# A change to a kernel

A Trainium2 kernel in Tile. Each change is traced through the code before it is run; then its result is given, and at the end why.

## The inputs

From the reference program:

~~~python
D_MODEL = 1024
BATCH = 1
SEQ = 512
DEPTH = 1
HEAD_DIM = 64
RWKV_HEADS = 8
RWKV_WIDTH = RWKV_HEADS * HEAD_DIM
ATT_Q_HEADS = 8
ATT_KV_HEADS = 2
ATT_GROUP = ATT_Q_HEADS // ATT_KV_HEADS
ATT_WIDTH = ATT_Q_HEADS * HEAD_DIM
KV_WIDTH = ATT_KV_HEADS * HEAD_DIM
WINDOW = 128
BLOCK = 128
DECAY_LORA = 32
ICLR_LORA = 32
GATE_LORA = 96
D_FF = 2816
N_BRANCH = 2
RMS_EPS = 1e-6
GN_EPS = 64e-5
RWKV_COLS = 3 * RWKV_WIDTH + DECAY_LORA + ICLR_LORA + GATE_LORA
ATT_COLS = ATT_WIDTH + 2 * KV_WIDTH
GATE_COLS = N_BRANCH * D_MODEL
IN_COLS = RWKV_COLS + ATT_COLS + GATE_COLS
kernel_name = "rwkv7_swa_sink_macaron_hybrid"
_first_inputs = setup_inputs
_narrow_inputs = setup_inputs
~~~

The reference program's inputs, by name, type and shape:

~~~text
x: float32 [1, 512, 1024]
ffn1_norm: float32 [1, 1024]
ffn1_w_gate: float32 [1, 1024, 2816]
ffn1_w_up: float32 [1, 1024, 2816]
ffn1_w_down: float32 [1, 2816, 1024]
mix_norm: float32 [1, 1024]
w_in: float32 [1, 1024, 4512]
rwkv_mu: float32 [1, 1696]
rwkv_w0: float32 [1, 512]
rwkv_w_lora_up: float32 [1, 32, 512]
rwkv_a0: float32 [1, 512]
rwkv_a_lora_up: float32 [1, 32, 512]
rwkv_g_lora_up: float32 [1, 96, 512]
rwkv_k_k: float32 [1, 512]
rwkv_k_a: float32 [1, 512]
rwkv_r_k: float32 [1, 8, 64]
rwkv_ln_w: float32 [1, 512]
rwkv_ln_b: float32 [1, 512]
attn_q_norm: float32 [1, 64]
attn_k_norm: float32 [1, 64]
attn_sinks: float32 [1, 8]
w_branch_rwkv: float32 [1, 512, 1024]
w_branch_attn: float32 [1, 512, 1024]
w_out: float32 [1, 1024, 1024]
ffn2_norm: float32 [1, 1024]
ffn2_w_gate: float32 [1, 1024, 2816]
ffn2_w_up: float32 [1, 1024, 2816]
ffn2_w_down: float32 [1, 2816, 1024]
final_norm: float32 [1, 1024]
~~~

## The kernel

This version passes the check below. Parts that the changes do not touch are left out, as marked.

~~~python
from contextlib import ExitStack, contextmanager
import concourse.bass as bass
import concourse.tile as tile
from concourse import mybir
from concourse._compat import with_exitstack
from concourse.masks import make_identity
F32 = mybir.dt.float32
F32R = mybir.dt.float32r
U8 = mybir.dt.uint8
AF = mybir.ActivationFunctionType
ALU = mybir.AluOpType
AX = mybir.AxisListType
P = 128
T = 512
RW = 512
D = 1024
KT = D // P
DFF = 2816
FT = DFF // P
HALVES = ((0, 12), (12, 10))
HD = 64
C = 64
NCH = T // C
NB = T // P
DECAY = 0.6065306597126334
RMS_EPS = 1e-6
GN_EPS = 64e-5
NEG = -1.0e30
TINY = 1.0e-24
COL_R, COL_K, COL_V, COL_L = 0, 512, 1024, 1536
COL_Q, COL_AK, COL_AV, COL_GR, COL_GA = 1696, 2208, 2336, 2464, 3488
WU = 512
WB = {"a": (4, 4, 4), "b": (3, 3, 3)}
ORDER = ("f0 k0 q0 f1 w0 q1 a0 f2 w1 q2 a1 f3 w2 q3 a2 w3 a3 " + " ".join(f"g{c}" for c in range(16))).split()
class InOrder:
    def __init__(self, tc, engine):
        self.tc, self.engine = tc, engine
    def __getattr__(self, name):
        f = getattr(self.engine, name)
        return lambda *a, **k: self.tc.keep_in_program_order(f(*a, **k))
@with_exitstack
def hybrid_layer_kernel(
    ctx: ExitStack,
    tc: tile.TileContext,
# ... lines 45 to 52 left out
):
    nc = tc.nc
    v, s, g, pe, dma = nc.vector, nc.scalar, nc.gpsimd, nc.tensor, nc.sync
    ALLP = slice(0, P)
    const = ctx.enter_context(tc.tile_pool(name="const", bufs=1))
    big = ctx.enter_context(tc.tile_pool(name="big", bufs=1))
    wpool = ctx.enter_context(tc.tile_pool(name="wpool", bufs=4))
    gp = ctx.enter_context(tc.tile_pool(name="gp", bufs=1))
    dram = ctx.enter_context(tc.tile_pool(name="dram", bufs=1, space=bass.MemoryType.DRAM))
    cur = {}
    ps = ctx.enter_context(tc.tile_pool(name="ps", bufs=4, space=bass.MemoryType.PSUM))
    def debug(name, ap):
        if dbg is not None and name in dbg:
            dma.dma_start(out=dbg[name], in_=ap)
    BUFS = {"g": 8, "t": 4, "hl": 4, "sm": 2, "fs": 2, "pt": 2, "AR": 2, "UV": 2, "GT": 2, "AF": 3, "GI": 1,
            "bv": 2, "qn": 2, "S": 3, "tb": 2, "gt": 1, "xt": 4, "P1": 1, "rq": 2, "rd": 2, "Z": 2, "YT": 2, "h": 24, "mg": 32, "o": 1}
    def slot(tag="g", shape=(P, T), dtype=F32, name=None):
        pool = gp if tag in ("g", "t", "hl", "sm", "fs", "gt") else cur["p"]
        return pool.tile(list(shape), dtype, tag=tag, name=name or tag, bufs=BUFS.get(tag, 1))
    @contextmanager
    def phase(name):
        with tc.tile_pool(name=name, bufs=1) as p_:
            cur["p"] = p_
            yield
    def psmm(st="a"):
        return ps.tile([P, T], F32, tag="mm" + st, name="mm", bufs=1)
    def pssm(st="a"):
        return ps.tile([P, T], F32, tag="sm" + st, name="sm", bufs=3)
    def load_raw(src, nk, nc_, st):
        raw = wpool.tile([P, WU], F32, tag="wr" + st, name="wr", bufs=WB[st][0])
        dma.dma_start(out=raw[:, :nk * nc_].rearrange("p (k c) -> p k c", c=nc_), in_=src)
        return raw
    def split_w(raw, nk, nc_, st):
        n = nk * nc_
        nb = WB[st]
        hi = wpool.tile([P, WU], F32R, tag="wh" + st, name="wh", bufs=nb[1])
        lo = wpool.tile([P, WU], F32R, tag="wl" + st, name="wl", bufs=nb[2])
        s.copy(out=hi[:, :n], in_=raw[:, :n])
        v.tensor_tensor(out=lo[:, :n], in0=raw[:, :n], in1=hi[:, :n].bitcast(F32), op=ALU.subtract)
        return (hi[:, :n].rearrange("p (k c) -> p k c", c=nc_),
                lo[:, :n].rearrange("p (k c) -> p k c", c=nc_))
    def load_cols(w, c0, ncols, k0=0, k1=KT, st="a", raws=None):
        r = []
        view = None if raws else w.rearrange("(k p) c -> p k c", p=P)
        step = WU // ncols
        for k in range(k0, k1, step):
            n = min(step, k1 - k)
            raw = raws.pop(0) if raws else load_raw(view[:, k:k + n, c0:c0 + ncols], n, ncols, st)
            hi, lo = split_w(raw, n, ncols, st)
            r += [(hi[:, i, :], lo[:, i, :]) for i in range(n)]
        return r
    def mm3(acc, lhs, rhs, first=True, last=True):
        n = len(lhs)
        for k in range(n):
            (ah, al), (bh, bl) = lhs[k], rhs[k]
            pe.matmul(acc, lhsT=ah, rhs=bh, start=(first and k == 0), stop=False)
            pe.matmul(acc, lhsT=ah, rhs=bl, start=False, stop=False)
            pe.matmul(acc, lhsT=al, rhs=bh, start=False, stop=(last and k == n - 1))
    def split(src, hi, lo):
        s.copy(out=hi, in_=src)
        v.tensor_tensor(out=lo, in0=src, in1=hi.bitcast(F32), op=ALU.subtract)
    ident = const.tile([P, P], F32, name="ident")
    make_identity(nc, ident)
    ones = const.tile([P, P], F32, name="ones")
    g.memset(ones, 1.0)
    bones = const.tile([P, P], F32, name="bones")
# ... lines 119 to 121 left out
    eps_rms = const.tile([P, 1], F32, name="eps_rms")
# ... lines 123 to 127 left out
    dma.dma_start(out=fn1[0:KT, :], in_=ffn1_norm[0].rearrange("(n p) -> n p", p=P))
    xtok = []
    first = {}
    def load_x(j):
        t_ = slot("xt", (P, NB, 2 * P))
        dma.dma_start(out=t_, in_=xv[:, :, j * 2 * P:(j + 1) * 2 * P])
        xtok.append(t_)
    def load_first(which, w, u, st):
        view = w.rearrange("(k p) c -> p k c", p=P)
        first.setdefault(which, []).append(load_raw(view[:, 4 * u:4 * u + 4, 0:P], 4, P, st))
# ... lines 138 to 147 left out
    fn1c = const.tile([P, KT], F32, name="fn1c")
    v.tensor_copy(out=fn1c, in_=vps[:, 0:KT])
    xT = [slot("g", name="xT") for k in range(KT)]
    x1d = dram.tile([D, T], F32, name="x1d")
    xh = [big.tile([P, T], F32R, name=f"xh{k}") for k in range(KT)]
    xl = [big.tile([P, T], F32R, name=f"xl{k}") for k in range(KT)]
    xhl = list(zip(xh, xl))
    rs = big.tile([P, T], F32, name="rs")
    def gain_split(k, src, gcol):
        a = s.activation(xh[k], src, AF.Copy, scale=gcol)
        return a, v.scalar_tensor_tensor(out=xl[k], in0=src, scalar=gcol, in1=xh[k].bitcast(F32),
                                         op0=ALU.mult, op1=ALU.subtract)
    ssq_acc = {}
    def ssq_add(k, src, e=None):
        sq = slot("t")
        s.activation(sq, src, AF.Square)
        if k == 0:
            ssq_acc["t"] = sq
        else:
            o = slot("t")
            e = e or (v if k in (1, 3, 5, 7) else g)
            e.tensor_tensor(out=o, in0=ssq_acc["t"], in1=sq, op=ALU.add)
            ssq_acc["t"] = o
    def newton(var, y0, o, tag="t", add=None):
        t_ = slot(tag)
        s.activation(t_, y0, AF.Square)
        if add is None:
            v.tensor_tensor(out=t_, in0=var, in1=t_, op=ALU.mult)
        else:
            v.scalar_tensor_tensor(out=t_, in0=var, scalar=add, in1=t_, op0=ALU.add, op1=ALU.mult)
        v.scalar_tensor_tensor(out=o, in0=t_, scalar=-3.0, in1=y0, op0=ALU.add, op1=ALU.mult)
    def rs_finish():
        p_ = pssm()
        pe.matmul(p_, lhsT=ones, rhs=ssq_acc["t"], start=True, stop=True)
        var = slot("t")
        s.activation(var, p_, AF.Identity, scale=1.0 / D, bias=eps_rms)
        y0 = slot("t")
        s.activation(y0, var, AF.Abs_reciprocal_sqrt)
        m_ = slot("t")
        newton(var, y0, m_)
        v.tensor_scalar(out=rs, in0=m_, scalar1=-0.5, scalar2=None, op0=ALU.mult)
# ... lines 189 to 191 left out
    def first_split(j):
        wgu[j] += load_cols(None, 0, P, 0, 4, st="ab"[j], raws=first["gu"[j]])
    def first_mm(k):
        for j in (0, 1):
            mm3(pgu[j], wgu[j][k:k + 1], xhl[k:k + 1], first=(k == 0), last=(k + 1 == KT))
    for k in range(KT):
        p_ = psmm("ab"[k % 2])
# ... lines 199 to 220 left out
    cen = const.tile([P, HD], F32, name="cen")
# ... lines 222 to 224 left out
    gmask = const.tile([P, 3, C], F32, name="gmask")
# ... lines 226 to 231 left out
    mcur = const.tile([P, P], F32, name="mcur")
# ... lines 233 to 235 left out
    pprev = const.tile([P, P], U8, name="pprev")
# ... lines 237 to 241 left out
    negs = const.tile([P, 1], F32, name="negs")
    g.memset(negs, NEG)
    smask = const.tile([P, NCH, C], F32, name="smask")
    g.memset(smask, 1.0)
    g.memset(smask[:, :, 0:1], 0.0)
    ctiny = const.tile([P, 1], F32, name="ctiny")
    g.memset(ctiny, -TINY)
    ctiny2 = const.tile([P, 1], F32, name="ctiny2")
    g.memset(ctiny2, TINY)
    eps_gn = const.tile([P, 1], F32, name="eps_gn")
# ... lines 252 to 256 left out
    def add_rows(name, ap, n):
        nonlocal pos
        g.dma_start(out=vin[pos:pos + n, 0:ap.shape[-1]], in_=ap)
        rows[name] = pos
        pos += n
# ... lines 262 to 274 left out
    NV = pos
    def ffn_h(wg, wu, f0, nf, ahead=None):
        hh = []
        for f in range(f0, f0 + nf):
# ... lines 279 to 297 left out
    for hi_, (f0, nf) in enumerate(HALVES):
        hh = ffn_h(ffn1_w_gate[0], ffn1_w_up[0], f0, nf, [pgu, nextw] if hi_ == 0 else None)
        if hi_ == 0:
# ... lines 301 to 303 left out
            vec = const.tile([P, NV], F32, name="vec")
            v.tensor_copy(out=vec, in_=vps[:, 0:NV])
            def col(name, i=0):
                return vec[:, rows[name] + i:rows[name] + i + 1]
            mu0 = rows["mu"]
            omu = const.tile([P, 14], F32, name="omu")
            v.tensor_scalar(out=omu, in0=vec[:, mu0:mu0 + 14], scalar1=-1.0, scalar2=1.0, op0=ALU.mult, op1=ALU.add)
            hkk = const.tile([P, 4], F32, name="hkk")
            v.tensor_scalar(out=hkk, in0=vec[:, rows["k_k"]:rows["k_k"] + 4], scalar1=0.5, scalar2=None, op0=ALU.mult)
            omka = const.tile([P, 4], F32, name="omka")
            v.tensor_scalar(out=omka, in0=vec[:, rows["k_a"]:rows["k_a"] + 4], scalar1=-1.0, scalar2=1.0,
                            op0=ALU.mult, op1=ALU.add)
            hlnw = const.tile([P, 4], F32, name="hlnw")
            v.tensor_scalar(out=hlnw, in0=vec[:, rows["ln_w"]:rows["ln_w"] + 4], scalar1=-0.5, scalar2=None, op0=ALU.mult)
            qkg = const.tile([P, 2], F32, name="qkg")
            v.tensor_tensor(out=qkg[:, 0:1], in0=col("qn"), in1=col("kn"), op=ALU.mult)
            v.tensor_scalar(out=qkg[:, 1:2], in0=qkg[:, 0:1], scalar1=-0.5 * HD ** -0.5, scalar2=None, op0=ALU.mult)
            sink = const.tile([P, 8], F32, name="sink")
# ... lines 322 to 336 left out
    win = w_in[0]
    def evac_shift(p_, mi, o, n=P):
        pt = slot("pt", (P, T + 4))
        g.memset(pt[:, 0:1], 0.0)
        v.tensor_tensor(out=pt[:n, 1:T + 1], in0=p_[:n], in1=rs[:n], op=ALU.mult)
        s.activation(o[:n], pt[:n, 1:T + 1], AF.Copy, scale=omu[:n, mi:mi + 1])
        v.scalar_tensor_tensor(out=o[:n], in0=pt[:n, 0:T], scalar=vec[:n, mu0 + mi:mu0 + mi + 1],
                               in1=o[:n], op0=ALU.mult, op1=ALU.add)
        return o
    mix1 = phase("mix1")
# ... lines 347 to 359 left out
    lod = dram.tile([3, RW, T], F32, name="lod")
    lw = load_cols(win, COL_L, 192)
    p0 = pssm()
    mm3(p0, [(a[:, 0:P], b[:, 0:P]) for a, b in lw], xhl)
    evac_shift(p0, 12, l0, HD)
    p1 = pssm("b")
    mm3(p1, [(a[:, HD:HD + P], b[:, HD:HD + P]) for a, b in lw], xhl)
    evac_shift(p1, 13, l1, 96)
    s.activation(l0[0:32], l0[0:32], AF.Tanh)
    s.activation(l1[0:96], l1[0:96], AF.Sigmoid)
    for i in range(4):
        cs = slice(i * P, (i + 1) * P)
        for kind, (w_, l_, k0, k1) in enumerate(((wlo, l0, 0, 32), (wlo, l0, 32, 64), (glo, l1, 0, 96))):
            pz = pssm()
            pe.matmul(pz, lhsT=w_[k0:k1, cs], rhs=l_[k0:k1], start=True, stop=True)
            o = slot("g")
            if kind == 2:
                s.copy(out=o, in_=pz)
            else:
                s.activation(o, pz, AF.Sigmoid, bias=col(("w0", "a0")[kind], i))
            dma.dma_start(out=lod[kind, cs, :], in_=o)
    ARs = [slot("AR", (P, NCH, 3, C)) for i in (0, 1)]
    for a_ in ARs:
        for h in (0, 1):
            hs = slice(h * HD, (h + 1) * HD)
            g.tensor_copy(out=a_[hs, :, 2, :],
                          in_=ident[hs, hs].unsqueeze(1).broadcast_to([HD, NCH, C]))
# ... lines 387 to 389 left out
    def lod_load(kind, i):
        o = slot("g")
        dma.dma_start(out=o, in_=lod[kind, i * P:(i + 1) * P, :])
        return o
    yd_ = dram.tile([D, T], F32, name="yd_")
    def prep(i, km, rm, vm):
        sg = lod_load(0, i)
        av = lod_load(1, i)
        AR = ARs[i % 2]
# ... lines 399 to 411 left out
        s.activation(E3, dc, AF.Exp, scale=DECAY)
        q = slot("hl", (P, NCH), name="qn")
        v.tensor_tensor(out=q[:, 0:NCH - 1], in0=eM[:, 1:NCH], in1=c3(E2)[:, 0:NCH - 1, C - 1], op=ALU.mult)
        sq = slot("t")
        s.activation(sq, km, AF.Square, scale=col("k_k", i))
        pss = pssm()
        pe.matmul(pss, lhsT=bones, rhs=sq, start=True, stop=True)
        var = slot("t")
        s.activation(var, pss, AF.Relu, bias=ctiny)
        y0 = slot("t")
        s.activation(y0, var, AF.Abs_reciprocal_sqrt, bias=ctiny2)
        m_ = slot("t")
        newton(var, y0, m_, add=TINY)
        nkk = slot("t")
        v.scalar_tensor_tensor(out=nkk, in0=km, scalar=hkk[:, i:i + 1], in1=m_, op0=ALU.mult, op1=ALU.mult)
        v.tensor_tensor(out=AR[:, :, 0, :], in0=c3(nkk), in1=c3(E1), op=ALU.mult)
        BK = slot("BK", (P, NCH, 3, C))
        v.scalar_tensor_tensor(out=nkk, in0=nkk, scalar=-1.0, in1=av, op0=ALU.mult, op1=ALU.mult)
        v.tensor_tensor(out=BK[:, :, 1, :], in0=c3(nkk), in1=c3(E3), op=ALU.mult)
        s.activation(av, av, AF.Identity, scale=col("k_a", i), bias=omka[:, i:i + 1])
        v.tensor_tensor(out=km, in0=km, in1=av, op=ALU.mult)
        v.tensor_tensor(out=BK[:, :, 0, :], in0=c3(km), in1=c3(E3), op=ALU.mult)
        s.copy(out=BK[:, :, 2, :], in_=BK[:, :, 0, :])
        v.tensor_tensor(out=AR[:, :, 1, :], in0=c3(rm), in1=c3(E2), op=ALU.mult)
        v.scalar_tensor_tensor(out=rm, in0=rm, scalar=col("r_k", i), in1=km, op0=ALU.mult, op1=ALU.mult)
        pb = pssm()
        pe.matmul(pb, lhsT=bones, rhs=rm, start=True, stop=True)
        bv = slot("bv")
        v.tensor_tensor(out=bv, in0=pb, in1=vm, op=ALU.mult)
        GT = slot("GT", (P, NCH, 2, 192))
        gm = gmask.rearrange("p a c -> p (a c)").unsqueeze(1).broadcast_to([P, 2, 192])
        for n in range(0, NCH, 2):
            for h, lo_ in ((0, 1), (1, 0)):
                hs = slice(h * HD, (h + 1) * HD)
                pg = pssm()[:, 0:384].rearrange("p (m c) -> p m c", m=2)
                for m in (0, 1):
                    pe.matmul(pg[:, m, :], lhsT=BK[hs, n + m, lo_:lo_ + 2, :], rhs=AR[hs, n + m, :, :],
                              start=True, stop=True)
                v.tensor_tensor(out=GT[:, n:n + 2, h, :], in0=pg, in1=gm, op=ALU.mult)
        pvv = pssm()
        for n in range(NCH):
            ns = slice(n * C, (n + 1) * C)
            pe.matmul(pvv[HD:P, ns], lhsT=vm[0:HD, ns], rhs=cen[0:HD, :], start=True, stop=True)
            pe.matmul(pvv[0:HD, ns], lhsT=vm[HD:P, ns], rhs=cen[HD:P, :], start=True, stop=True)
        UV = slot("UV", (P, NCH, 2, C))
        s.copy(out=UV[HD:P, :, 0, :], in_=c3(pvv)[HD:P])
        v.tensor_copy(out=UV[0:HD, :, 1, :], in_=c3(pvv)[0:HD])
        return dict(AR=AR, GT=GT, UV=UV, q=q, bv=bv)
    def blocks(t, b, i, j):
        base = t[:, i * b:(i + 1) * b, j * b:(j + 1) * b]
        ap = [list(q_) for q_ in base.ap]
        return bass.AP(tensor=base.tensor, offset=base.offset, ap=[ap[0], [2 * b * 17, 8 // b], ap[1], ap[2]])
    def bmm(o, a_, b_, pr, n, b):
        pv_ = pr[:, 0:n * b ** 3].rearrange("p (m s c u) -> p m s c u", m=n, s=b, c=b)
        sh = [HD, b, b, b]
        for m in range(n):
            v.tensor_tensor(out=pv_[:, m], in0=a_[:, m].unsqueeze(2).broadcast_to(sh),
                            in1=b_[:, m].rearrange("p u c -> p c u").unsqueeze(1).broadcast_to(sh), op=ALU.mult)
        v.tensor_reduce(out=o, in_=pv_, axis=AX.X, op=ALU.add)
    def solve(st):
        GT = st["GT"]
        GI = slot("GI", (P, NCH, C))
        g.memset(GI, 0.0)
        U = slot("U", (HD, 16, 16))
        Y = slot("Y", (HD, 16, 16))
        Yf = Y.rearrange("p s u -> p (s u)")
        Uf = U.rearrange("p s u -> p (s u)")
        g.memset(Y, 0.0)
        g.memset(Yf[:, 0:256:17], 1.0)
        ud = dram.tile([2, HD, NCH, HD], F32, name="ud", bufs=2)
        yd = dram.tile([HD, 16, 16], F32, name="yd", bufs=2)
        for h in (0, 1):
            dma.dma_start(out=ud[h], in_=GT[h * HD:(h + 1) * HD, :, h, 0:HD])
        bl = [(h, d) for h in (0, 1) for d in range(4)]
        for h, d in bl:
            p0 = h * 32 + d * 8
            dma.dma_start(out=U[p0:p0 + 8],
                          in_=ud[h, d * 16:(d + 1) * 16, :, d * 16:(d + 1) * 16].rearrange("s n u -> n s u"))
        v.tensor_copy(out=Yf[:, 1:256:34], in_=Uf[:, 1:256:34])
        for b in (2, 4, 8):
            pr = slot("pr", (HD, 512))
            V = slot("V", (HD, 64))[:, 0:8 * b].rearrange("p (m s c) -> p m s c", s=b, c=b)
            bmm(V, blocks(Y, b, 0, 0), blocks(U, b, 0, 1), pr, 8 // b, b)
            bmm(blocks(Y, b, 0, 1), V, blocks(Y, b, 1, 1), pr, 8 // b, b)
        dma.dma_start(out=yd, in_=Y)
        for h, d in bl:
            p0 = h * 32 + d * 8
            r0 = h * HD + d * 16
            dma.dma_start(out=GI[r0:r0 + 16, :, d * 16:(d + 1) * 16], in_=yd[p0:p0 + 8].rearrange("n s c -> s n c"))
        st["GI"] = GI
    def wkv(i, st):
        AR, GT, UV, GI, q = st["AR"], st["GT"], st["UV"], st["GI"], st["q"]
        HS = (slice(0, HD), slice(HD, P))
        OS = (slice(HD, P), slice(0, HD))
        YT = slot("YT", (P, NCH, C))
        v.transpose(YT, GI)
        half = lambda t, j: t.rearrange("p n (d e c) -> p n d e c", d=2, e=2)[:, :, :, j, :]
        YTh, GIh, P1 = half(YT, 0), half(GI, 1), P1s[0]
        p1 = pssm()[:, 0:256].rearrange("p (n d c) -> p n d c", d=2, c=16)
        for n in range(NCH):
            for h in (0, 1):
                pe.matmul(p1[HS[h], n], lhsT=GT[HS[h], n, h, 0:C], rhs=YTh[HS[h], n], start=True, stop=True)
        P1h = half(P1, 0)
        for d in (0, 1):
            s.copy(out=P1h[:, :, d, :], in_=p1[:, :, d, :])
        p2 = pssm()[:, 0:256].rearrange("p (n d c) -> p n d c", d=2, c=16)
        for n in range(NCH):
            for h in (0, 1):
                pe.matmul(p2[HS[h], n], lhsT=P1[HS[h], n, :], rhs=GIh[HS[h], n], start=True, stop=True)
        v.tensor_tensor(out=GIh, in0=p2, in1=GIh, op=ALU.add)
        Y1T = slot("YT")
        Y1Tv = Y1T[:, 0:256].rearrange("p (n c) -> p n c", c=32)
        v.transpose(Y1Tv[0:32], GI[0:32, :, 0:32])
        v.transpose(Y1Tv[64:96], GI[64:96, :, 0:32])
        p1 = pssm()
        for n in range(NCH):
            for h in (0, 1):
                r0 = h * HD
                pe.matmul(p1[r0:r0 + HD, n * 32:(n + 1) * 32], lhsT=GT[r0:r0 + 32, n, h, 0:64],
                          rhs=Y1Tv[r0:r0 + 32, n, :], start=True, stop=True)
        P1 = slot("YT")
        s.copy(out=P1[:, 0:256], in_=p1[:, 0:256])
        p2 = pssm()
        for n in range(NCH):
            for h in (0, 1):
                r0 = h * HD
                pe.matmul(p2[r0:r0 + 32, n * 32:(n + 1) * 32], lhsT=P1[r0 + 32:r0 + HD, n * 32:(n + 1) * 32],
                          rhs=GI[r0 + 32:r0 + HD, n, 32:64], start=True, stop=True)
        p2v = p2[:, 0:256].rearrange("p (n c) -> p n c", c=32)
        v.tensor_copy(out=GI[0:32, :, 32:64], in_=p2v[0:32])
        s.copy(out=GI[64:96, :, 32:64], in_=p2v[64:96])
        Ah = slot("t")
        Ahv = Ah.rearrange("p (n c) -> p n c", c=C)
        AWs = [slot("AF", (P, 4, 2, C), name="AW") for _ in (0, 1)]
        pw = pssm().rearrange("p (n c) -> p n c", c=C)
        for n in range(NCH):
            for h in (0, 1):
                pe.matmul(pw[HS[h], n, :], lhsT=AR[HS[h], n, 0, :], rhs=ident[HS[h], HS[h]], start=True, stop=True)
        for m in (0, 1):
            s.copy(out=AWs[m][:, :, 0, :], in_=pw[:, 4 * m:4 * m + 4])
        pw = pssm().rearrange("p (n c) -> p n c", c=C)
        for n in range(NCH):
            for h in (0, 1):
                pe.matmul(pw[HS[h], n, :], lhsT=GT[OS[h], n, h, 0:C], rhs=UV[OS[h], n, h, :], start=True, stop=True)
        for m in (0, 1):
            v.tensor_copy(out=AWs[m][:, :, 1, :], in_=pw[:, 4 * m:4 * m + 4])
        RFs = [slot("AF", (P, 4, 2, C), name="RF") for _ in (0, 1)]
        for n4 in (0, 4):
            pa = pssm()
            pav = pa.rearrange("p (n a c) -> p n a c", n=4, a=2)
            for n in range(4):
                for h in (0, 1):
                    pe.matmul(pav[HS[h], n, :, :], lhsT=GI[HS[h], n4 + n, :], rhs=AWs[n4 // 4][HS[h], n, :, :],
                              start=True, stop=True)
            s.copy(out=Ahv[:, n4:n4 + 4, :], in_=pav[:, :, 0, :])
            v.tensor_copy(out=UV[0:HD, n4:n4 + 4, 0, :], in_=pav[0:HD, :, 1, :])
            s.copy(out=UV[HD:P, n4:n4 + 4, 1, :], in_=pav[HD:P, :, 1, :])
            pf_ = pssm()
            pfv = pf_.rearrange("p (n c) -> p n c", n=4)
            for n in range(4):
                for h in (0, 1):
                    pe.matmul(pfv[HS[h], n, :], lhsT=Ahv[HS[h], n4 + n, :], rhs=GT[HS[h], n4 + n, h, C:3 * C],
                              start=True, stop=True)
            v.tensor_tensor(out=RFs[n4 // 4].rearrange("p n a c -> p n (a c)"), in0=pfv,
                            in1=AR[:, n4:n4 + 4, 1:3, :].rearrange("p n a c -> p n (a c)"), op=ALU.add)
        py = pssm()
        Z = None
        for n in range(NCH):
            ns = slice(n * C, (n + 1) * C)
            for h in (0, 1):
                pe.matmul(py[HS[h], ns], lhsT=UV[:, n, h, :], rhs=GT[:, n, h, C:2 * C],
                          start=True, stop=(n == 0))
            if n > 0:
                for h in (0, 1):
                    pe.matmul(py[HS[h], ns], lhsT=Z[HS[h], :], rhs=RFs[n // 4][HS[h], n % 4, 0, :], start=False, stop=True)
            if n < NCH - 1:
                pz = pssm()
                for h in (0, 1):
                    pe.matmul(pz[HS[h], 0:C], lhsT=GT[:, n, h, 2 * C:3 * C], rhs=UV[:, n, h, :],
                              start=True, stop=(n == 0))
                if n > 0:
                    for h in (0, 1):
                        pe.matmul(pz[HS[h], 0:C], lhsT=RFs[n // 4][HS[h], n % 4, 1, :], rhs=Z[HS[h], :], start=False, stop=True)
                Z = slot("Z", (P, C))
                s.activation(Z, pz[:, 0:C], AF.Copy, scale=q[:, n:n + 1])
        gl = lod_load(2, i)
        ysb = slot("o")
        s.copy(out=ysb, in_=py)
        sq = slot("t")
        s.activation(sq, py, AF.Square)
        pv_ = pssm()
        pe.matmul(pv_, lhsT=bones, rhs=sq, start=True, stop=True)
        var = slot("t")
        s.activation(var, pv_, AF.Identity, scale=1.0 / HD, bias=eps_gn)
        y0 = slot("t")
        s.activation(y0, var, AF.Abs_reciprocal_sqrt)
        m_ = slot("t")
        newton(var, y0, m_)
        v.tensor_tensor(out=ysb, in0=ysb, in1=m_, op=ALU.mult)
        v.tensor_scalar(out=ysb, in0=ysb, scalar1=hlnw[:, i:i + 1], scalar2=col("ln_b", i),
                        op0=ALU.mult, op1=ALU.add)
        v.tensor_tensor(out=ysb, in0=ysb, in1=st["bv"], op=ALU.add)
        v.tensor_tensor(out=ysb, in0=ysb, in1=gl, op=ALU.mult)
        debug(f"yr{i}", ysb)
        dma.dma_start(out=yd_[i * P:(i + 1) * P, :], in_=ysb)
    def proj1(c0, st="a"):
        p_ = psmm(st)
        mm3(p_, load_cols(win, c0, P, st=st), xhl)
        return p_
    def qk_norm(p_, gcol, o):
        v.tensor_tensor(out=o, in0=p_, in1=rs, op=ALU.mult)
        sq = slot("tb")
        s.activation(sq, o, AF.Square)
        pss = pssm("b")
        pe.matmul(pss, lhsT=bones, rhs=sq, start=True, stop=True)
        var = slot("tb")
        s.activation(var, pss, AF.Identity, scale=1.0 / HD, bias=eps_rms)
        y0 = slot("tb")
        s.activation(y0, var, AF.Abs_reciprocal_sqrt)
        newton(var, y0, y0, "S")
        v.scalar_tensor_tensor(out=o, in0=o, scalar=gcol, in1=y0, op0=ALU.mult, op1=ALU.mult)
    def att_kv():
        kn = slot("kn")
        qk_norm(proj1(COL_AK), qkg[:, 1:2], kn)
        ks = slot("ks")
        for h in (0, 1):
            dma.dma_start(out=ks[h * HD:(h + 1) * HD, :], in_=kn[(1 - h) * HD:(2 - h) * HD, :])
        vT = slot("tb")
        v.tensor_tensor(out=vT, in0=proj1(COL_AV), in1=rs, op=ALU.mult)
        pvt = pssm("b")
        for b in range(NB):
            pe.transpose(pvt[:, b * P:(b + 1) * P], vT[:, b * P:(b + 1) * P], ident)
        vtok = slot("vtok")
        s.copy(out=vtok, in_=pvt)
        vtv = vtok.rearrange("p (b c) -> p b c", c=P)
        return (kn, ks), vtv
    def att_q(i):
        p_ = proj1(COL_Q + i * P)
        qr = slot("qn")
        s.copy(out=qr, in_=p_)
        sq = slot("tb")
        s.activation(sq, p_, AF.Square)
        pq = pssm("b")[:, 0:2 * NB].rearrange("p (b h) -> p b h", h=2)
        for b in range(NB):
            pe.matmul(pq[:, b, :], lhsT=sq[:, b * P:(b + 1) * P], rhs=bones[:, 0:P:HD], start=True, stop=True)
        rq = slot("rq", (P, 4, NB, 2))
        var, y0, t0, o = (rq[:, j] for j in range(4))
        v.tensor_tensor(out=var, in0=pq, in1=rsc[:, 1, :].unsqueeze(2).broadcast_to([P, NB, 2]), op=ALU.mult)
        v.tensor_scalar(out=var, in0=var, scalar1=RMS_EPS, scalar2=None, op0=ALU.add)
        s.activation(y0, var, AF.Abs_reciprocal_sqrt)
        v.tensor_tensor(out=t0, in0=y0, in1=y0, op=ALU.mult)
        v.tensor_tensor(out=t0, in0=t0, in1=var, op=ALU.mult)
        v.tensor_scalar(out=t0, in0=t0, scalar1=-0.5, scalar2=1.5, op0=ALU.mult, op1=ALU.add)
        v.tensor_tensor(out=o, in0=t0, in1=y0, op=ALU.mult)
        v.tensor_tensor(out=o, in0=o, in1=rsc[:, 0, :].unsqueeze(2).broadcast_to([P, NB, 2]), op=ALU.mult)
        return qr, o
    def att(i, q_, kd, vtv):
        qn, rq = q_
        kv = i // 2
        po = pssm("b").rearrange("p (b h c) -> p b h c", b=NB, h=2)
        rd = slot("rd", (P, NB, 2))
        for h in (0, 1):
            hq = 2 * i + h
            hs = slice(h * HD, (h + 1) * HD)
            S = slot("S")
            Sv = S.rearrange("p (b c) -> p b c", c=P)
            for b2 in (0, 1):
                pS = pssm("b")
                pSv = pS.rearrange("p (b a c) -> p b a c", b=2, a=2)
                for bb in (0, 1):
                    b = 2 * b2 + bb
                    qs = qn[hs, b * P:(b + 1) * P]
                    if b == 0:
                        pe.matmul(pSv[:, 0, 1, :], lhsT=qs, rhs=kd[(kv + h) % 2][hs, 0:P], start=True, stop=True)
                    else:
                        pe.matmul(pSv[:, bb, :, :], lhsT=qs, rhs=kd[(kv + h) % 2][hs, (b - 1) * P:(b + 1) * P],
                                  start=True, stop=True)
                s.copy(out=Sv[:, 2 * b2:2 * b2 + 2, :], in_=pSv[:, :, 1, :])
                for bb in (0, 1):
                    b = 2 * b2 + bb
                    v.copy_predicated(out=Sv[:, b, :], mask=pprev, data=negs.broadcast_to([P, P]) if b == 0 else pSv[:, bb, 0, :])
            sm = slot("sm", (P, 4, 8))
            mx, nm, es, dn = (sm[:, a, 0:4] for a in range(4))
            v.tensor_reduce(out=mx, in_=Sv, axis=AX.X, op=ALU.max)
            v.tensor_tensor(out=mx, in0=mx, in1=rq[:, :, h], op=ALU.mult)
            v.tensor_scalar(out=nm, in0=mx, scalar1=sink[:, hq:hq + 1], scalar2=-1.0, op0=ALU.max, op1=ALU.mult)
            for b in range(NB):
                s.activation(Sv[:, b, :], Sv[:, b, :], AF.Exp, scale=rq[:, b, h:h + 1], bias=nm[:, b:b + 1],
                             accum_out=dn[:, b:b + 1])
            s.activation(es, nm, AF.Exp, bias=sink[:, hq:hq + 1])
            v.tensor_tensor(out=dn, in0=dn, in1=es, op=ALU.add)
            v.reciprocal(out=rd[:, :, h], in_=dn)
            pT = pssm("b")
            for b in range(NB):
                pe.transpose(pT[:, b * P:(b + 1) * P], Sv[:, b, :], ident)
            pTv = pT.rearrange("p (b c) -> p b c", c=P)
            Pc, Pp = slot("S", name="Pc"), slot("S", name="Pp")
            v.tensor_tensor(out=Pc.rearrange("p (b c) -> p b c", c=P), in0=pTv,
                            in1=mcur.unsqueeze(1).broadcast_to([P, NB, P]), op=ALU.mult)
            v.tensor_tensor(out=Pp[:, 0:3 * P], in0=pT[:, P:4 * P], in1=Pc[:, P:4 * P], op=ALU.subtract)
            for b in range(NB):
                bs = slice(b * P, (b + 1) * P)
                pe.matmul(po[:, b, h, :], lhsT=Pc[:, bs], rhs=vtv[:, b, kv * HD:(kv + 1) * HD],
                          start=True, stop=(b == 0))
                if b > 0:
                    pe.matmul(po[:, b, h, :], lhsT=Pp[:, (b - 1) * P:b * P], rhs=vtv[:, b - 1, kv * HD:(kv + 1) * HD],
                              start=False, stop=True)
        ot = slot("S", name="ot")
        v.tensor_tensor(out=ot.rearrange("p (b h c) -> p b h c", b=NB, h=2).rearrange("p b h c -> p (b h) c"),
                        in0=po.rearrange("p b h c -> p (b h) c"),
                        in1=rd.rearrange("p b h -> p (b h)").unsqueeze(2).broadcast_to([P, 2 * NB, HD]), op=ALU.mult)
        pt2 = pssm("b")
        for b in range(NB):
            pe.transpose(pt2[:, b * P:(b + 1) * P], ot[:, b * P:(b + 1) * P], ident)
        o = slot("S", name="ya")
        s.copy(out=o, in_=pt2)
        dma.dma_start(out=yd_[(4 + i) * P:(5 + i) * P, :], in_=o)
        debug(f"ya{i}", o)
    def krv(i):
        return [evac_shift(proj1(c0 + i * P), m0 + i, slot("g")) for c0, m0 in ((COL_K, 4), (COL_R, 0), (COL_V, 8))]
    def front(i):
        st = prep(i, *krv(i))
        solve(st)
        return st
    gd = dram.tile([2 * D, T], F32, name="gd")
    def gates(c):
        t_ = slot("gt")
        v.tensor_tensor(out=t_, in0=proj1(COL_GR + c * P, "ba"[c >= 8 and c % 2]), in1=rs, op=ALU.mult)
        dma.dma_start(out=gd[c * P:(c + 1) * P, :], in_=t_)
    st = [None] * 4
    kvs = None
    qs = [None] * 4
    for step in ORDER:
        what, i = step[0], int(step[1:])
        if what == "f":
            st[i] = front(i)
        elif what == "w":
            wkv(i, st[i])
        elif what == "k":
            kvs = att_kv()
        elif what == "a":
            att(i, qs[i], *kvs)
        elif what == "q":
            qs[i] = att_q(i)
        else:
            gates(i)
    mix1.__exit__(None, None, None)
    with phase("mix2"):
        mg = []
        ys = []
        for i in range(KT):
            o = slot("g")
            dma.dma_start(out=o, in_=yd_[i * P:(i + 1) * P, :])
            h_ = slot("mg", dtype=F32R)
            l_ = slot("mg", dtype=F32R)
            split(o, h_, l_)
            ys.append((h_, l_))
# ... lines 769 to 807 left out
    rcol = const.tile([P, NB], F32, name="rcol")
# ... lines 809 to 814 left out
    fs = const.tile([P, NB, 8], F32, name="fs")
    ov = out[0].rearrange("(b p) d -> p b d", p=P)
    for hi_, (f0, nf) in enumerate(HALVES):
# ... lines 818 to 826 left out
            def down(f, b):
                bs = slice(b * P, (b + 1) * P)
                mm3(pds[b], [(a[:, bs], c[:, bs]) for a, c in hh[f:f + 1]], wd[f:f + 1],
                    first=(f == 0), last=(f + 1 == nf))
# ... lines 831 to 857 left out
_INS = ["x", "ffn1_norm", "ffn1_w_gate", "ffn1_w_up", "ffn1_w_down", "mix_norm", "w_in", "rwkv_mu", "rwkv_w0",
# ... lines 859 to 861 left out
_OUTS = [((1, 512, 1024), "float32")]
def kernel(**inputs):
# ... lines 864 to 870 left out
    for name in _INS:
        a = _np.ascontiguousarray(inputs[name])
        arrays[f"in_{name}_dram"] = a
        args.append(nc.dram_tensor(f"in_{name}_dram", a.shape, _mybir.dt.from_np(a.dtype), kind="ExternalInput").ap())
    for i, (shape, dtype) in enumerate(_OUTS):
        dt = _mybir.dt.from_np(_np.dtype(dtype))
        args.append(nc.dram_tensor(f"out_{i}_dram", shape, dt, kind="ExternalOutput").ap())
# ... lines 878 to 883 left out
~~~

## The check

Each version is built for the chip and then run in the instruction-level simulator with its race detector on. The run must end, and the outputs must be finite and agree with the reference within bounds. A version can fail by a data race, a semaphore race, a deadlock, NaN or inf, wrong values, a read of memory that it has not written, or a refusal by the build. The simulator fills memory that was never written with NaN and refuses most reads of bytes that still belong to an earlier tile. Tile gives a tile its slot at its first write; tiles of one tag take their slots in the order in which the code first writes them, while other ready work may be reordered; a deadlock over slots is found when the kernel is built.

## Change 1, to the kernel above

~~~diff
--- before.py
+++ after.py
@@ -31,13 +31,34 @@
 COL_Q, COL_AK, COL_AV, COL_GR, COL_GA = 1696, 2208, 2336, 2464, 3488
 WU = 512
 WB = {"a": (4, 4, 4), "b": (3, 3, 3)}
-ORDER = ("f0 k0 q0 f1 w0 q1 a0 f2 w1 q2 a1 f3 w2 q3 a2 w3 a3 " + " ".join(f"g{c}" for c in range(16))).split()
+JOBS = ("k0 r0 v0 K V q0 k1 r1 v1 q1 g0 g1 k2 r2 v2 g2 q2 g3 k3 r3 v3 g4 q3 g5 "
+        + " ".join(f"g{c}" for c in range(6, 16))).split()
+STEPS = "p0 c p1 w0 a1 p2 w1 a2 p3 w2 a3 w3".split()
+RATIO = 1.4
 class InOrder:
     def __init__(self, tc, engine):
         self.tc, self.engine = tc, engine
     def __getattr__(self, name):
         f = getattr(self.engine, name)
         return lambda *a, **k: self.tc.keep_in_program_order(f(*a, **k))
+class Interleaved:
+    def __init__(self, pe, ahead):
+        self.pe, self.ahead, self.credit = pe, ahead, 0.0
+    def spend(self, ns):
+        self.credit += RATIO * ns
+        while self.credit > 0:
+            self.credit -= next(self.ahead, 1e9)
+    def matmul(self, out, lhsT, rhs, **k):
+        self.pe.matmul(out, lhsT=lhsT, rhs=rhs, **k)
+        self.spend(4 * max(_free(lhsT), _free(rhs)) / 2.4)
+    def transpose(self, out, in_, ident):
+        self.pe.transpose(out, in_, ident)
+        self.spend(_free(in_) / 2.4)
+def _free(a):
+    n = 1
+    for d in a.shape[1:]:
+        n *= d
+    return n
 @with_exitstack
 def hybrid_layer_kernel(
     ctx: ExitStack,
@@ -367,11 +388,52 @@
     evac_shift(p1, 13, l1, 96)
     s.activation(l0[0:32], l0[0:32], AF.Tanh)
     s.activation(l1[0:96], l1[0:96], AF.Sigmoid)
+    gd = dram.tile([2 * D, T], F32, name="gd")
+    COLS = {"k": COL_K, "r": COL_R, "v": COL_V, "q": COL_Q, "K": COL_AK, "V": COL_AV, "g": COL_GR}
+    SHIFT = {"k": 4, "r": 0, "v": 8}
+    done = {}
+    def finish(what, p_):
+        c, i = what[0], int(what[1:] or 0)
+        if c in SHIFT:
+            o = evac_shift(p_, SHIFT[c] + i, slot("g"))
+        elif c == "q":
+            o = slot("qn")
+            s.copy(out=o, in_=p_)
+        else:
+            o = slot({"g": "gt", "K": "kn", "V": "S"}[c])
+            v.tensor_tensor(out=o, in0=p_, in1=rs, op=ALU.mult)
+            if c == "g":
+                dma.dma_start(out=gd[i * P:(i + 1) * P, :], in_=o)
+        done[what] = o
+    def dense_stream():
+        units = [(j, u) for j in range(len(JOBS)) for u in (0, 1)]
+        ws = []
+        for n, (j, u) in enumerate(units):
+            sx = "ab"[j % 2]
+            while len(ws) <= min(n + 2, len(units) - 1):
+                j2, u2 = units[len(ws)]
+                c0 = COLS[JOBS[j2][0]] + int(JOBS[j2][1:] or 0) * P
+                ws.append(load_cols(win, c0, P, 4 * u2, 4 * u2 + 4, st="ab"[j2 % 2]))
+            if u == 0:
+                p_ = psmm(sx)
+            for k in range(4):
+                mm3(p_, ws[n][k:k + 1], xhl[4 * u + k:4 * u + k + 1], first=(u + k == 0), last=(u == 1 and k == 3))
+                yield 640.0
+            if u == 1:
+                finish(JOBS[j], p_)
+                yield 0.0
+    dense = dense_stream()
+    sp = Interleaved(pe, dense)
+    def need(what):
+        while what not in done:
+            next(dense)
+        return done.pop(what)
+    st = [None] * 4
     for i in range(4):
         cs = slice(i * P, (i + 1) * P)
         for kind, (w_, l_, k0, k1) in enumerate(((wlo, l0, 0, 32), (wlo, l0, 32, 64), (glo, l1, 0, 96))):
             pz = pssm()
-            pe.matmul(pz, lhsT=w_[k0:k1, cs], rhs=l_[k0:k1], start=True, stop=True)
+            sp.matmul(pz, lhsT=w_[k0:k1, cs], rhs=l_[k0:k1], start=True, stop=True)
             o = slot("g")
             if kind == 2:
                 s.copy(out=o, in_=pz)
@@ -415,7 +477,7 @@
         sq = slot("t")
         s.activation(sq, km, AF.Square, scale=col("k_k", i))
         pss = pssm()
-        pe.matmul(pss, lhsT=bones, rhs=sq, start=True, stop=True)
+        sp.matmul(pss, lhsT=bones, rhs=sq, start=True, stop=True)
         var = slot("t")
         s.activation(var, pss, AF.Relu, bias=ctiny)
         y0 = slot("t")
@@ -435,7 +497,7 @@
         v.tensor_tensor(out=AR[:, :, 1, :], in0=c3(rm), in1=c3(E2), op=ALU.mult)
         v.scalar_tensor_tensor(out=rm, in0=rm, scalar=col("r_k", i), in1=km, op0=ALU.mult, op1=ALU.mult)
         pb = pssm()
-        pe.matmul(pb, lhsT=bones, rhs=rm, start=True, stop=True)
+        sp.matmul(pb, lhsT=bones, rhs=rm, start=True, stop=True)
         bv = slot("bv")
         v.tensor_tensor(out=bv, in0=pb, in1=vm, op=ALU.mult)
         GT = slot("GT", (P, NCH, 2, 192))
@@ -445,14 +507,14 @@
                 hs = slice(h * HD, (h + 1) * HD)
                 pg = pssm()[:, 0:384].rearrange("p (m c) -> p m c", m=2)
                 for m in (0, 1):
-                    pe.matmul(pg[:, m, :], lhsT=BK[hs, n + m, lo_:lo_ + 2, :], rhs=AR[hs, n + m, :, :],
+                    sp.matmul(pg[:, m, :], lhsT=BK[hs, n + m, lo_:lo_ + 2, :], rhs=AR[hs, n + m, :, :],
                               start=True, stop=True)
                 v.tensor_tensor(out=GT[:, n:n + 2, h, :], in0=pg, in1=gm, op=ALU.mult)
         pvv = pssm()
         for n in range(NCH):
             ns = slice(n * C, (n + 1) * C)
-            pe.matmul(pvv[HD:P, ns], lhsT=vm[0:HD, ns], rhs=cen[0:HD, :], start=True, stop=True)
-            pe.matmul(pvv[0:HD, ns], lhsT=vm[HD:P, ns], rhs=cen[HD:P, :], start=True, stop=True)
+            sp.matmul(pvv[HD:P, ns], lhsT=vm[0:HD, ns], rhs=cen[0:HD, :], start=True, stop=True)
+            sp.matmul(pvv[0:HD, ns], lhsT=vm[HD:P, ns], rhs=cen[HD:P, :], start=True, stop=True)
         UV = slot("UV", (P, NCH, 2, C))
         s.copy(out=UV[HD:P, :, 0, :], in_=c3(pvv)[HD:P])
         v.tensor_copy(out=UV[0:HD, :, 1, :], in_=c3(pvv)[0:HD])
@@ -510,14 +572,14 @@
         p1 = pssm()[:, 0:256].rearrange("p (n d c) -> p n d c", d=2, c=16)
         for n in range(NCH):
             for h in (0, 1):
-                pe.matmul(p1[HS[h], n], lhsT=GT[HS[h], n, h, 0:C], rhs=YTh[HS[h], n], start=True, stop=True)
+                sp.matmul(p1[HS[h], n], lhsT=GT[HS[h], n, h, 0:C], rhs=YTh[HS[h], n], start=True, stop=True)
         P1h = half(P1, 0)
         for d in (0, 1):
             s.copy(out=P1h[:, :, d, :], in_=p1[:, :, d, :])
         p2 = pssm()[:, 0:256].rearrange("p (n d c) -> p n d c", d=2, c=16)
         for n in range(NCH):
             for h in (0, 1):
-                pe.matmul(p2[HS[h], n], lhsT=P1[HS[h], n, :], rhs=GIh[HS[h], n], start=True, stop=True)
+                sp.matmul(p2[HS[h], n], lhsT=P1[HS[h], n, :], rhs=GIh[HS[h], n], start=True, stop=True)
         v.tensor_tensor(out=GIh, in0=p2, in1=GIh, op=ALU.add)
         Y1T = slot("YT")
         Y1Tv = Y1T[:, 0:256].rearrange("p (n c) -> p n c", c=32)
@@ -527,7 +589,7 @@
         for n in range(NCH):
             for h in (0, 1):
                 r0 = h * HD
-                pe.matmul(p1[r0:r0 + HD, n * 32:(n + 1) * 32], lhsT=GT[r0:r0 + 32, n, h, 0:64],
+                sp.matmul(p1[r0:r0 + HD, n * 32:(n + 1) * 32], lhsT=GT[r0:r0 + 32, n, h, 0:64],
                           rhs=Y1Tv[r0:r0 + 32, n, :], start=True, stop=True)
         P1 = slot("YT")
         s.copy(out=P1[:, 0:256], in_=p1[:, 0:256])
@@ -535,7 +597,7 @@
         for n in range(NCH):
             for h in (0, 1):
                 r0 = h * HD
-                pe.matmul(p2[r0:r0 + 32, n * 32:(n + 1) * 32], lhsT=P1[r0 + 32:r0 + HD, n * 32:(n + 1) * 32],
+                sp.matmul(p2[r0:r0 + 32, n * 32:(n + 1) * 32], lhsT=P1[r0 + 32:r0 + HD, n * 32:(n + 1) * 32],
                           rhs=GI[r0 + 32:r0 + HD, n, 32:64], start=True, stop=True)
         p2v = p2[:, 0:256].rearrange("p (n c) -> p n c", c=32)
         v.tensor_copy(out=GI[0:32, :, 32:64], in_=p2v[0:32])
@@ -546,13 +608,13 @@
         pw = pssm().rearrange("p (n c) -> p n c", c=C)
         for n in range(NCH):
             for h in (0, 1):
-                pe.matmul(pw[HS[h], n, :], lhsT=AR[HS[h], n, 0, :], rhs=ident[HS[h], HS[h]], start=True, stop=True)
+                sp.matmul(pw[HS[h], n, :], lhsT=AR[HS[h], n, 0, :], rhs=ident[HS[h], HS[h]], start=True, stop=True)
         for m in (0, 1):
             s.copy(out=AWs[m][:, :, 0, :], in_=pw[:, 4 * m:4 * m + 4])
         pw = pssm().rearrange("p (n c) -> p n c", c=C)
         for n in range(NCH):
             for h in (0, 1):
-                pe.matmul(pw[HS[h], n, :], lhsT=GT[OS[h], n, h, 0:C], rhs=UV[OS[h], n, h, :], start=True, stop=True)
+                sp.matmul(pw[HS[h], n, :], lhsT=GT[OS[h], n, h, 0:C], rhs=UV[OS[h], n, h, :], start=True, stop=True)
         for m in (0, 1):
             v.tensor_copy(out=AWs[m][:, :, 1, :], in_=pw[:, 4 * m:4 * m + 4])
         RFs = [slot("AF", (P, 4, 2, C), name="RF") for _ in (0, 1)]
@@ -561,7 +623,7 @@
             pav = pa.rearrange("p (n a c) -> p n a c", n=4, a=2)
             for n in range(4):
                 for h in (0, 1):
-                    pe.matmul(pav[HS[h], n, :, :], lhsT=GI[HS[h], n4 + n, :], rhs=AWs[n4 // 4][HS[h], n, :, :],
+                    sp.matmul(pav[HS[h], n, :, :], lhsT=GI[HS[h], n4 + n, :], rhs=AWs[n4 // 4][HS[h], n, :, :],
                               start=True, stop=True)
             s.copy(out=Ahv[:, n4:n4 + 4, :], in_=pav[:, :, 0, :])
             v.tensor_copy(out=UV[0:HD, n4:n4 + 4, 0, :], in_=pav[0:HD, :, 1, :])
@@ -570,7 +632,7 @@
             pfv = pf_.rearrange("p (n c) -> p n c", n=4)
             for n in range(4):
                 for h in (0, 1):
-                    pe.matmul(pfv[HS[h], n, :], lhsT=Ahv[HS[h], n4 + n, :], rhs=GT[HS[h], n4 + n, h, C:3 * C],
+                    sp.matmul(pfv[HS[h], n, :], lhsT=Ahv[HS[h], n4 + n, :], rhs=GT[HS[h], n4 + n, h, C:3 * C],
                               start=True, stop=True)
             v.tensor_tensor(out=RFs[n4 // 4].rearrange("p n a c -> p n (a c)"), in0=pfv,
                             in1=AR[:, n4:n4 + 4, 1:3, :].rearrange("p n a c -> p n (a c)"), op=ALU.add)
@@ -579,19 +641,19 @@
         for n in range(NCH):
             ns = slice(n * C, (n + 1) * C)
             for h in (0, 1):
-                pe.matmul(py[HS[h], ns], lhsT=UV[:, n, h, :], rhs=GT[:, n, h, C:2 * C],
+                sp.matmul(py[HS[h], ns], lhsT=UV[:, n, h, :], rhs=GT[:, n, h, C:2 * C],
                           start=True, stop=(n == 0))
             if n > 0:
                 for h in (0, 1):
-                    pe.matmul(py[HS[h], ns], lhsT=Z[HS[h], :], rhs=RFs[n // 4][HS[h], n % 4, 0, :], start=False, stop=True)
+                    sp.matmul(py[HS[h], ns], lhsT=Z[HS[h], :], rhs=RFs[n // 4][HS[h], n % 4, 0, :], start=False, stop=True)
             if n < NCH - 1:
                 pz = pssm()
                 for h in (0, 1):
-                    pe.matmul(pz[HS[h], 0:C], lhsT=GT[:, n, h, 2 * C:3 * C], rhs=UV[:, n, h, :],
+                    sp.matmul(pz[HS[h], 0:C], lhsT=GT[:, n, h, 2 * C:3 * C], rhs=UV[:, n, h, :],
                               start=True, stop=(n == 0))
                 if n > 0:
                     for h in (0, 1):
-                        pe.matmul(pz[HS[h], 0:C], lhsT=RFs[n // 4][HS[h], n % 4, 1, :], rhs=Z[HS[h], :], start=False, stop=True)
+                        sp.matmul(pz[HS[h], 0:C], lhsT=RFs[n // 4][HS[h], n % 4, 1, :], rhs=Z[HS[h], :], start=False, stop=True)
                 Z = slot("Z", (P, C))
                 s.activation(Z, pz[:, 0:C], AF.Copy, scale=q[:, n:n + 1])
         gl = lod_load(2, i)
@@ -600,7 +662,7 @@
         sq = slot("t")
         s.activation(sq, py, AF.Square)
         pv_ = pssm()
-        pe.matmul(pv_, lhsT=bones, rhs=sq, start=True, stop=True)
+        sp.matmul(pv_, lhsT=bones, rhs=sq, start=True, stop=True)
         var = slot("t")
         s.activation(var, pv_, AF.Identity, scale=1.0 / HD, bias=eps_gn)
         y0 = slot("t")
@@ -614,46 +676,36 @@
         v.tensor_tensor(out=ysb, in0=ysb, in1=gl, op=ALU.mult)
         debug(f"yr{i}", ysb)
         dma.dma_start(out=yd_[i * P:(i + 1) * P, :], in_=ysb)
-    def proj1(c0, st="a"):
-        p_ = psmm(st)
-        mm3(p_, load_cols(win, c0, P, st=st), xhl)
-        return p_
-    def qk_norm(p_, gcol, o):
-        v.tensor_tensor(out=o, in0=p_, in1=rs, op=ALU.mult)
+    def qk_norm(x_, gcol, o):
         sq = slot("tb")
-        s.activation(sq, o, AF.Square)
+        s.activation(sq, x_, AF.Square)
         pss = pssm("b")
-        pe.matmul(pss, lhsT=bones, rhs=sq, start=True, stop=True)
+        sp.matmul(pss, lhsT=bones, rhs=sq, start=True, stop=True)
         var = slot("tb")
         s.activation(var, pss, AF.Identity, scale=1.0 / HD, bias=eps_rms)
         y0 = slot("tb")
         s.activation(y0, var, AF.Abs_reciprocal_sqrt)
         newton(var, y0, y0, "S")
-        v.scalar_tensor_tensor(out=o, in0=o, scalar=gcol, in1=y0, op0=ALU.mult, op1=ALU.mult)
-    def att_kv():
-        kn = slot("kn")
-        qk_norm(proj1(COL_AK), qkg[:, 1:2], kn)
+        v.scalar_tensor_tensor(out=o, in0=x_, scalar=gcol, in1=y0, op0=ALU.mult, op1=ALU.mult)
+    def att_kv(kraw, vT):
+        kn = kraw
+        qk_norm(kraw, qkg[:, 1:2], kn)
         ks = slot("ks")
         for h in (0, 1):
             dma.dma_start(out=ks[h * HD:(h + 1) * HD, :], in_=kn[(1 - h) * HD:(2 - h) * HD, :])
-        vT = slot("tb")
-        v.tensor_tensor(out=vT, in0=proj1(COL_AV), in1=rs, op=ALU.mult)
         pvt = pssm("b")
         for b in range(NB):
-            pe.transpose(pvt[:, b * P:(b + 1) * P], vT[:, b * P:(b + 1) * P], ident)
+            sp.transpose(pvt[:, b * P:(b + 1) * P], vT[:, b * P:(b + 1) * P], ident)
         vtok = slot("vtok")
         s.copy(out=vtok, in_=pvt)
         vtv = vtok.rearrange("p (b c) -> p b c", c=P)
         return (kn, ks), vtv
-    def att_q(i):
-        p_ = proj1(COL_Q + i * P)
-        qr = slot("qn")
-        s.copy(out=qr, in_=p_)
+    def att_q(qr):
         sq = slot("tb")
-        s.activation(sq, p_, AF.Square)
+        s.activation(sq, qr, AF.Square)
         pq = pssm("b")[:, 0:2 * NB].rearrange("p (b h) -> p b h", h=2)
         for b in range(NB):
-            pe.matmul(pq[:, b, :], lhsT=sq[:, b * P:(b + 1) * P], rhs=bones[:, 0:P:HD], start=True, stop=True)
+            sp.matmul(pq[:, b, :], lhsT=sq[:, b * P:(b + 1) * P], rhs=bones[:, 0:P:HD], start=True, stop=True)
         rq = slot("rq", (P, 4, NB, 2))
         var, y0, t0, o = (rq[:, j] for j in range(4))
         v.tensor_tensor(out=var, in0=pq, in1=rsc[:, 1, :].unsqueeze(2).broadcast_to([P, NB, 2]), op=ALU.mult)
@@ -682,9 +734,9 @@
                     b = 2 * b2 + bb
                     qs = qn[hs, b * P:(b + 1) * P]
                     if b == 0:
-                        pe.matmul(pSv[:, 0, 1, :], lhsT=qs, rhs=kd[(kv + h) % 2][hs, 0:P], start=True, stop=True)
+                        sp.matmul(pSv[:, 0, 1, :], lhsT=qs, rhs=kd[(kv + h) % 2][hs, 0:P], start=True, stop=True)
                     else:
-                        pe.matmul(pSv[:, bb, :, :], lhsT=qs, rhs=kd[(kv + h) % 2][hs, (b - 1) * P:(b + 1) * P],
+                        sp.matmul(pSv[:, bb, :, :], lhsT=qs, rhs=kd[(kv + h) % 2][hs, (b - 1) * P:(b + 1) * P],
                                   start=True, stop=True)
                 s.copy(out=Sv[:, 2 * b2:2 * b2 + 2, :], in_=pSv[:, :, 1, :])
                 for bb in (0, 1):
@@ -703,7 +755,7 @@
             v.reciprocal(out=rd[:, :, h], in_=dn)
             pT = pssm("b")
             for b in range(NB):
-                pe.transpose(pT[:, b * P:(b + 1) * P], Sv[:, b, :], ident)
+                sp.transpose(pT[:, b * P:(b + 1) * P], Sv[:, b, :], ident)
             pTv = pT.rearrange("p (b c) -> p b c", c=P)
             Pc, Pp = slot("S", name="Pc"), slot("S", name="Pp")
             v.tensor_tensor(out=Pc.rearrange("p (b c) -> p b c", c=P), in0=pTv,
@@ -711,10 +763,10 @@
             v.tensor_tensor(out=Pp[:, 0:3 * P], in0=pT[:, P:4 * P], in1=Pc[:, P:4 * P], op=ALU.subtract)
             for b in range(NB):
                 bs = slice(b * P, (b + 1) * P)
-                pe.matmul(po[:, b, h, :], lhsT=Pc[:, bs], rhs=vtv[:, b, kv * HD:(kv + 1) * HD],
+                sp.matmul(po[:, b, h, :], lhsT=Pc[:, bs], rhs=vtv[:, b, kv * HD:(kv + 1) * HD],
                           start=True, stop=(b == 0))
                 if b > 0:
-                    pe.matmul(po[:, b, h, :], lhsT=Pp[:, (b - 1) * P:b * P], rhs=vtv[:, b - 1, kv * HD:(kv + 1) * HD],
+                    sp.matmul(po[:, b, h, :], lhsT=Pp[:, (b - 1) * P:b * P], rhs=vtv[:, b - 1, kv * HD:(kv + 1) * HD],
                               start=False, stop=True)
         ot = slot("S", name="ot")
         v.tensor_tensor(out=ot.rearrange("p (b h c) -> p b h c", b=NB, h=2).rearrange("p b h c -> p (b h) c"),
@@ -722,39 +774,24 @@
                         in1=rd.rearrange("p b h -> p (b h)").unsqueeze(2).broadcast_to([P, 2 * NB, HD]), op=ALU.mult)
         pt2 = pssm("b")
         for b in range(NB):
-            pe.transpose(pt2[:, b * P:(b + 1) * P], ot[:, b * P:(b + 1) * P], ident)
+            sp.transpose(pt2[:, b * P:(b + 1) * P], ot[:, b * P:(b + 1) * P], ident)
         o = slot("S", name="ya")
         s.copy(out=o, in_=pt2)
         dma.dma_start(out=yd_[(4 + i) * P:(5 + i) * P, :], in_=o)
         debug(f"ya{i}", o)
-    def krv(i):
-        return [evac_shift(proj1(c0 + i * P), m0 + i, slot("g")) for c0, m0 in ((COL_K, 4), (COL_R, 0), (COL_V, 8))]
-    def front(i):
-        st = prep(i, *krv(i))
-        solve(st)
-        return st
-    gd = dram.tile([2 * D, T], F32, name="gd")
-    def gates(c):
-        t_ = slot("gt")
-        v.tensor_tensor(out=t_, in0=proj1(COL_GR + c * P, "ba"[c >= 8 and c % 2]), in1=rs, op=ALU.mult)
-        dma.dma_start(out=gd[c * P:(c + 1) * P, :], in_=t_)
-    st = [None] * 4
-    kvs = None
-    qs = [None] * 4
-    for step in ORDER:
-        what, i = step[0], int(step[1:])
-        if what == "f":
-            st[i] = front(i)
-        elif what == "w":
+    for what in STEPS:
+        i = int(what[1:] or 0)
+        if what[0] == "p":
+            st[i] = prep(i, *(need(c + str(i)) for c in "krv"))
+            solve(st[i])
+        elif what[0] == "w":
             wkv(i, st[i])
-        elif what == "k":
-            kvs = att_kv()
-        elif what == "a":
-            att(i, qs[i], *kvs)
-        elif what == "q":
-            qs[i] = att_q(i)
         else:
-            gates(i)
+            if what == "c":
+                kvs = att_kv(need("K"), need("V"))
+            att(i, att_q(need(f"q{i}")), *kvs)
+    for _ in dense:
+        pass
     mix1.__exit__(None, None, None)
     with phase("mix2"):
         mg = []
~~~

### Trace

1. Inventory, in diff order.
 - `ORDER` goes; `JOBS`, `STEPS`, `RATIO`, `Interleaved` and `_free` come.
 - `gd` moves up. `finish`, `dense_stream`, `need` and `sp` touch PSUM tags mma/mmb, the weight tags, and SBUF tags g, pt, qn, gt, kn, S.
 - The lod loop, `prep`, `wkv` and `att*` call `sp.matmul` or `sp.transpose` in place of `pe`.
 - `qk_norm`, `att_kv` and `att_q` take finished SBUF tiles; vT moves from tag tb to S.
 - `proj1`, `krv`, `front` and `gates` go; the step loop is rewritten and the generator is drained before `mix1.__exit__`.

2. Job list. k, r, v and q for 0..3 give 16, K and V give 2, and g0..g5 plus g6..g15 give 16: 34 jobs. Numbering: k0 0, r0 1, v0 2, K 3, V 4, q0 5, k1 6, r1 7, v1 8, q1 9, g0 10, g1 11, k2 12, r2 13, v2 14, g2 15, q2 16, g3 17, k3 18, r3 19, v3 20, g4 21, q3 22, g5 23. `int(what[1:] or 0)` gives 0 for K and V. The gate offset COL_GR + i*128 reaches 2464+1920 = 4384 and ends at 4512, which is COL_GA + 1024. `gd` rows are covered by 16*128 = 2048.

3. Weights. `load_cols(win, c0, P, 4*u2, 4*u2+4)` has step 512//128 = 4, so one raw tile and four (hi, lo) pairs. At n=0 the units loaded are 0, 1 (a) and 2 (b). At n=1 unit 3 (b) is added. At n=2 unit 4 (a) comes while a holds only finished units. Live at most two per letter, against 4 and 3 slots. At n=67 `min(69, 67)` stops the fetch. `xhl[4*u+k]` covers 0..7; `first` holds only at u=k=0 and `last` at u=1, k=3.

4. Does interleaving break PSUM groups? A dense group runs in tag mm+st, one bank each. `py`, left open by `stop=(n == 0)`, lies in tag sma. Banks: 2+3+3 = 8. The Trainium skill's page "PSUM — Partial Sum Buffer" states that first_mm clears bits only in its own bank × quadrants, so a dense start in another bank leaves `py` alone. Within `py`, the order per column block is unchanged: both starts in different quadrants, then both accumulations. The mm bank is reused after `finish` reads it, and Tile tracks that reuse.

5. Can the generator re-enter itself? `mm3` calls `pe`, not `sp`, and `finish` issues no matmul, so no. When it runs out, `next(self.ahead, 1e9)` makes the credit hugely negative and the loop ends. `need` uses a bare `next`, but every needed name is among the jobs and popped once.

6. Run-ahead, in jobs of 8*640 = 5120. Lod loop: 12 matmuls of 4*512/2.4 = 853.3, times 1.4 = 14336, giving 2.8 jobs. `need("v0")` moves the position to 3.0, with credit -384.
 - `prep`: 2*853.3 + 16*320 + 16*106.7 = 8533, times 1.4 = 11947, or 2.33 jobs.
 - `wkv`: about 23040, times 1.4 = 32256, or 6.3 jobs.
 - `att` with `att_q`: 6613+853 = 7467, times 1.4 = 10453, or 2.04 jobs. `att_kv` gives 0.3.
 - Positions: p0 ends 5.3; c needs q0 (6.0) and ends near 8.0; p1 needs v1 (9.0) and ends 11.3; w0 ends 17.6; a1 19.7; p2 22.0; w1 28.3; a2 30.3; p3 32.7; the rest drains.

7. Does tag qn (2 slots) deadlock? q1 finishes in p1, after a0's reads were written. q2 finishes in w0 and takes q0's slot, which att 0 has released; q1 and q2 are live. q3 finishes in w1 and takes q1's slot, released by a1. Each release precedes the claim in program order, so no cycle.

8. Tag S (3 slots): V is the only dense user, at job 4 inside p0. In `att_kv` the newton temporary takes a second slot, then the transposes free V. `att` then uses S, Pc, Pp as before. Tag kn: `kn = kraw`, one allocation, updated in place after `sq` reads it; ks and att read the result. Tag gt has one slot, freed by its store.

9. Tag g (8 slots). In p0, k0, r0, v0, sg and av make 5, and the dense jobs then running (K, V, part of q0) take none. In c, k1 comes, r1 and v1 at p1's start; p1 itself adds q1 and g0, no g tile. In w0, k2, r2, v2 and later `gl` make 4. Before p2, k3 is finished (position 19.7 is past 19), so p2 starts with k2, r2, v2, k3; sg and av make 6. Then r3 finishes around pss/pb, v3 later: 8 with nothing else.

10. Do E1, E2, E3 also lie in g? Their allocations are in left-out lines (399 to 411 of the first version). They are live across `newton`, where var, y0 and t_ hold three of tag t's four slots, so the three are not all in t. If three lay in g with sg still held, k3 would make nine and p2 would block on itself; if sg is dead or they have own tags, it fits. The printed lines do not decide it. r3 and v3 come after the E tiles and merely wait for their release; nothing later in prep's printed part claims g, so they cannot close a cycle.

11. Lod loop: k0 and r0 take g slots between the short-lived `o` tiles, each freed by its store. Correct names precede use: `evac_shift`, `omu`, `vec`, `rs` and `win` are defined above. The order krv in `need` matches `prep(i, km, rm, vm)`.

12. Values. K is multiplied by rs in `finish`, then squared and normalised, as before. `att_q` squares the SBUF copy of the same fp32 PSUM data. V times rs goes to `transpose` as before. The lod stores precede `lod_load` in code, and Tile tracks them. The new operands are VectorE or ScalarE reads of PSUM and SBUF; GpSimd only memsets pt in SBUF.

13. `Interleaved.matmul` passes start and stop through `**k`; `_free` multiplies `shape[1:]` and affects only pacing. `sp` is created before its first use, and the final `for _ in dense` writes all remaining gd rows before the phase closes.

14. Weighing: no fault is certain on the printed lines. The riskiest access is k3 claiming a g slot ahead of p2's unseen temporaries, where a deadlock is possible; for qn the closing fact is att(i-1) standing before q(i+1) in `STEPS` pacing. A pass is forecast, with slot deadlock as the chief alternative.

Verdict before the run: it passes the check (chance of passing: 70 in 100).

### Result

The version passed the check.

## Why change 1 passed

A near version deadlocked:

~~~text
DeadlockException: Deadlock detected!
Tile tb_3609 (needed by I-3610, InstActivation from kernel.py::681) is waiting for a slot of tag 'tb' (without tag= or offset=, a tile's tag is its name) of pool 'mix1' (bufs=2); all of that tag's slots are held by tb_3459, tb_3525.
Tile Y_6013 (needed by I-6014, InstMemset from kernel.py::541) is waiting for a slot of tag 'Y' (without tag= or offset=, a tile's tag is its name) of pool 'mix1' (bufs=1); all of that tag's slots are held by Y_5053.
[cut]
~~~

From that version to this one:

~~~diff
--- before.py
+++ after.py
@@ -401,5 +401,5 @@
             s.copy(out=o, in_=p_)
         else:
-            o = slot("gt" if c == "g" else "tb")
+            o = slot({"g": "gt", "K": "kn", "V": "S"}[c])
             v.tensor_tensor(out=o, in0=p_, in1=rs, op=ALU.mult)
             if c == "g":
@@ -689,5 +689,5 @@
         v.scalar_tensor_tensor(out=o, in0=x_, scalar=gcol, in1=y0, op0=ALU.mult, op1=ALU.mult)
     def att_kv(kraw, vT):
-        kn = slot("kn")
+        kn = kraw
         qk_norm(kraw, qkg[:, 1:2], kn)
         ks = slot("ks")
~~~

The change lets K and V be computed ahead by `dense_stream`, so both results sit in SBUF before `att_kv` begins. The place that could most easily break is their tag. `finish` uses `slot({"g": "gt", "K": "kn", "V": "S"}[c])`, and `kn = kraw` normalises K in place. Tag `tb`, with 2 slots, is then left to `sq`, `var` and `y0`: `y0` can take the slot of `sq` once the `pss` matmul has read it. V holds one of 3 `S` slots and the newton temporary takes a second, so neither blocks.

The near version put K and V in `tb`. Its message shows `tb_3609`, needed by an activation, with both slots held by `tb_3459` and `tb_3525`. These are likely K and V, and the waiting tile `sq`. K is still read by that activation and by the last line of `qk_norm`, and V by transposes into `pvt`, which takes its `smb` slot only after `pss`, whose matmul reads `sq`, so neither slot could be released. The `Y_6013` line is likely a consequence further on.

The rule is from the message and the code: a tile cannot get a slot whose holders still have readers that must themselves wait for that tile. The earlier kernel claimed `vT` from `tb` only after `qk_norm`, and read K from PSUM. The build stopped, so nothing reached a chip.

The trace in hindsight. Step 8 decided it: it placed V in `S`, K in `kn`, and followed the newton temporary and the transposes. It did not count `tb`, where `sq`, `var` and `y0` share 2 slots, which is the tag the near version choked on. The job counts, the 14336, 11947, 32256 and 10453 charges and the 34 jobs all recount correctly. Step 10 rested on the left-out lines of `prep`; the pass settles that doubt for the build: the temporaries there do not close a cycle over `g`. Step 14 ranked that doubt as the riskiest, while the near version's fault lay with K and V.

To carry over. When a result is moved ahead of the routine that consumes it, count that result among the holders of its tag, together with every temporary the routine claims before its last read. Do this for each tag it could occupy, since a tag with `bufs` of 2 and two waiting results leaves the first temporary no slot.
